# A change to a kernel

A Trainium2 kernel in Tile. Each change is traced through the code before it is run; then its result is given, and at the end why.

## The inputs

From the reference program:

~~~python
D_MODEL = 2048
BATCH = 1
SEQ = 256
DEPTH = 2
N_MIXERS = 2
N_ATTN = (DEPTH + 1) // 2
N_HGRN = DEPTH // 2
ATTN_HEAD_DIM = 64
ATTN_HEADS = D_MODEL // ATTN_HEAD_DIM
ATTN_KV_HEADS = ATTN_HEADS // 8
ATTN_GROUP = ATTN_HEADS // ATTN_KV_HEADS
WINDOW = 128
BLOCK = 128
ATTN_Q_DIM = ATTN_HEADS * ATTN_HEAD_DIM
ATTN_KV_DIM = ATTN_KV_HEADS * ATTN_HEAD_DIM
ATTN_IN_DIM = ATTN_Q_DIM + 2 * ATTN_KV_DIM
ATTN_SCALE = 1.0 / math.sqrt(ATTN_HEAD_DIM)
HGRN_EXPAND = 128
HGRN_HEADS = D_MODEL // HGRN_EXPAND
HGRN_DK = HGRN_EXPAND
HGRN_DV = D_MODEL // HGRN_HEADS
HGRN_FDIM = HGRN_HEADS * HGRN_DK
HGRN_IDIM = HGRN_HEADS * HGRN_DV
HGRN_IN_DIM = 2 * HGRN_FDIM + 2 * HGRN_IDIM
HGRN_SCALE = 1.0 / math.sqrt(HGRN_DK)
CHUNK = 64
D_FF = 4 * D_MODEL
N_MOD = 6
EPS = 1e-6
kernel_name = "hybrid_swa_hgrn2_block"
_first_inputs = setup_inputs
_narrow_inputs = setup_inputs
~~~

The reference program's inputs, by name, type and shape:

~~~text
x: float32 [1, 256, 2048]
c: float32 [1, 2048]
mod_w: float32 [2, 2048, 12288]
mod_b: float32 [2, 12288]
norm_mix: float32 [2, 2048]
norm_mlp: float32 [2, 2048]
attn_w_in: float32 [1, 2048, 2560]
attn_w_out: float32 [1, 2048, 2048]
attn_q_gain: float32 [1, 64]
attn_k_gain: float32 [1, 64]
attn_sinks: float32 [1, 32]
hgrn_w_in: float32 [1, 2048, 8192]
hgrn_w_out: float32 [1, 2048, 2048]
hgrn_o_gain: float32 [1, 16, 128]
hgrn_lb_logits: float32 [2, 2048]
mlp_w1: float32 [2, 2048, 8192]
mlp_w2: float32 [2, 8192, 2048]
~~~

## The kernel

This version passes the check below. Parts that the changes do not touch are left out, as marked.

~~~python
from contextlib import ExitStack
import concourse.bass as bass
import concourse.tile as tile
from concourse import mybir
from concourse._compat import with_exitstack
# ... lines 6 to 11 stand in the diff
P = 128
T = 256
D = 2048
KB = 16
F = 8192
NCHUNK = F // D
EPS = 1e-6
HEADS = 32
HD = 64
NQ = 16
HG = 16
NRAW = 5
LAG = 2
DT = 3
DV = 1
UN = 3
NB = 3
NW = 5
NCST = 553
LEAD = 2
# ... lines 32 to 37 stand in the diff
    def __getattr__(self, name):
        fn = getattr(self.engine, name)
        def call(*args, **kw):
            r = fn(*args, **kw)
            if self.pin and self.last:
                self.tc.add_manual_dep(
                    r.ins, self.last[-1],
# ... lines 45 to 50 left out
def trunk(ctx, tc, a, out):
    nc = tc.nc
    dve, act, sp, pool_q = nc.vector, nc.scalar, nc.sync, nc.gpsimd
    last = []
    pe, pep = Queue(tc, nc.tensor, last, False), Queue(tc, nc.tensor, last, True)
    const = ctx.enter_context(tc.tile_pool(name="const", bufs=1))
# ... lines 57 to 59 left out
    psum = ctx.enter_context(tc.tile_pool(name="psum", bufs=1, space=bass.MemoryType.PSUM))
    cst = const.tile([P, NCST], F32, tag="cst", name="cst")
    sp.dma_start(out=cst, in_=a["cst"])
    cond = const.tile([P, D], F32, tag="cond", name="cond")
    xt = [xpool.tile([P, 4, T], F32, tag=f"x{k}", name=f"x{k}") for k in range(4)]
    X = [xt[k // 4][:, k % 4, :] for k in range(KB)]
    col = iter(range(0, NCST))
    def part(n):
        c = next(col)
        for _ in range(n - 1):
            next(col)
        return cst[:, c:c + n]
    ccol, ident = part(KB), part(P)
    sel = cst[:, KB + P:KB + P + 32]
    part(2)
    quad, kq, ogain = part(1), part(2), part(HG)
    sink, nslope, slope2, inv = part(HEADS), part(HEADS), part(HEADS), part(4)
    lbl = part(2 * HG).rearrange("p (a b) -> p a b", a=2)
    gains = part(4 * KB).rearrange("p (a b) -> p a b", a=4)
    modb = part(192).rearrange("p (a b) -> p a b", a=2)
# ... lines 80 to 83 left out
    mods = const.tile([P, 2, 96], F32, tag="mods", name="mods")
    cth = const.tile([P, KB], F32, tag="cth", name="cth")
    act.activation(out=cth, in_=ccol, func=AF.Tanh, scale=0.5)
    dve.tensor_scalar(out=cth, in0=cth, scalar1=0.5, scalar2=0.5, op0=ALU.mult, op1=ALU.add)
    dve.tensor_tensor(out=ccol, in0=ccol, in1=cth, op=ALU.mult)
    for i in range(4):
        cd = tmp.tile([P, 4, P], F32, tag="w", name="cd", bufs=3)
# ... lines 91 to 97 stand in the diff
    om = const.tile([P, HG], F32, tag="om", name="om")
    l0, l1 = lbl[:, 0, :], lbl[:, 1, :]
    dve.tensor_tensor(out=om, in0=l0, in1=l1, op=ALU.max)
    dve.tensor_tensor(out=l0, in0=l0, in1=om, op=ALU.subtract)
    dve.tensor_tensor(out=l1, in0=l1, in1=om, op=ALU.subtract)
    act.activation(out=lbl, in_=lbl, func=AF.Exp)
    dve.tensor_tensor(out=om, in0=l0, in1=l1, op=ALU.add)
# ... lines 105 to 107 left out
    dve.tensor_tensor(out=lb, in0=l0, in1=l1, op=ALU.add)
    dve.tensor_tensor(out=lb, in0=lb, in1=l0, op=ALU.subtract)
    dve.tensor_scalar(out=om, in0=lb, scalar1=-1.0, scalar2=1.0, op0=ALU.mult, op1=ALU.add)
    def rsqrt(v, y, t, b):
        dve.tensor_scalar(out=y.bitcast(I32), in0=v.bitcast(I32), scalar1=-0.5,
                          scalar2=float(0x5F3759DF), op0=ALU.mult, op1=ALU.add)
        dve.tensor_scalar(out=b, in0=v, scalar1=-0.5, scalar2=None, op0=ALU.mult)
        for _ in range(3):
            dve.tensor_tensor(out=t, in0=y, in1=y, op=ALU.mult)
            dve.tensor_tensor(out=t, in0=t, in1=b, op=ALU.mult)
            dve.scalar_tensor_tensor(out=y, in0=t, scalar=1.5, in1=y, op0=ALU.add, op1=ALU.mult)
    seq = []
    wpos = []
    def put(items, mod_items=(), per=None):
        mod_items = list(mod_items)
        n = len(items)
        done = 0
        for i, it in enumerate(items):
            want = -(-len(mod_items) * (i + 1) // n) if per is None else min(len(mod_items), per(i))
            while done < want:
                seq.append(mod_items[done])
                done += 1
            wpos.append(len(seq))
            seq.append(("w", len(wpos) - 1, it))
        seq.extend(mod_items[done:])
    def mods_of(l, which, k0=0, n=KB):
        return [("m", l, which * 16 + j) for j in range(k0, k0 + n)]
    def two(l, w1, w2, k0, n):
        return [e for p in zip(mods_of(l, w1, k0, n), mods_of(l, w2, k0, n)) for e in p]
    def gsets(sets_, s0=0):
        return [("g", l, w * 16 + k, q, a["mod_g"][s0 + s, q])
                for s, (l, w, k) in enumerate(sets_) for q in range(4)]
    SH1, SC1, G1, SH2, SC2, G2 = range(6)
# ... lines 141 to 155 stand in the diff
    NO = len(order)
    while late:
# ... lines 158 to 165 stand in the diff
        if c > 0:
            rest += [a["mlp1a"][(c - 1) * 16 + n] for n in range(16)]
        rest += [a["mlp2"][0, n * NCHUNK + c] for n in range(16)]
    put(rest, mods_of(0, G2) + two(1, SC1, SH1, 0, KB) + mods_of(1, G1),
        per=lambda i: max(0, i - 16) * 64 // 84)
    put([a["hin"][i] for i in range(64)], two(1, SC2, SH2, 0, KB),
        per=lambda i: max(0, i - 4) * 32 // 56)
    put([a["hout"][n] for n in range(16)])
# ... lines 174 to 177 left out
    put(rest, mods_of(1, G2), per=lambda i: max(0, i - 8) // 4)
    raws = {}
    st = {"load": 0, "prep": 0, "w": 0, "hold": False}
    W = {}
    ready = set()
    def load_to(p):
        while st["load"] <= p and st["load"] < len(seq):
            e = seq[st["load"]]
            r = wpool.tile([P, D], F32, tag="raw", name="raw", bufs=NRAW)
            sp.dma_start(out=r, in_=a["mod_w"][e[1], e[2]] if e[0] == "m" else e[-1])
            raws[st["load"]] = r
            st["load"] += 1
# ... lines 190 to 197 stand in the diff
        if e[0] == "m":
            dve.tensor_tensor_reduce(out=r, in0=r, in1=cond, scale=1.0, scalar=0.0,
# ... lines 200 to 206 stand in the diff
                part = r[:, i * (D // 2):(i + 1) * (D // 2)]
                wh = wpool.tile([P, D // 2], F32R, tag="wh", name="wh")
                wl = wpool.tile([P, D // 2], F32R, tag="wl", name="wl")
                act.copy(out=wh, in_=part)
                dve.tensor_tensor(out=wl, in0=part, in1=wh.bitcast(F32), op=ALU.subtract)
                W[e[1]].append((wh, wl))
# ... lines 213 to 219 stand in the diff
        gv = st["gv"]
        for k in range(4):
            pe.matmul(gv[32 * k:32 * k + 32, :], lhsT=cst[:, 4 * q + k:4 * q + k + 32],
                      rhs=r[:, k * 2 * T:(k + 1) * 2 * T], start=(q == 0), stop=(q == 3))
        if q == 3:
            row = wt(2 * T)
            act.copy(out=row, in_=gv)
            def fin():
                tp = psum.tile([P, 4, P], F32, tag="sp", name="gt", bufs=2)
                for j in range(4):
                    pep.transpose(tp[:, j, :], row[:, j * P:(j + 1) * P], ident)
                dve.tensor_reduce(out=mods[:, l, col:col + 4],
                                  in_=tp.rearrange("p j (g c) -> p j g c", c=32)[:, :, :, 0],
                                  axis=AX.X, op=ALU.add)
                ready.update((l, col + j) for j in range(4))
            later(2, fin)
    def prep_mods(l, which, upto=KB):
        while any((l, which * 16 + k) not in ready for k in range(upto)):
            if any(e[0] == "m" and e[1:] == (l, which * 16 + k) or e[0] == "g" and e[1] == l
                   and 0 <= which * 16 + k - e[2] < 4
                   for k in range(upto) for e in seq[st["prep"]:]):
                prep_one()
            else:
                hook()
    class Feed:
        def __init__(self, l, half, rbs):
            self.a, self.k, self.H = (l, half, rbs), 0, []
        def poll(self, upto=KB):
            l, half, rbs = self.a
            while self.k < upto and all((l, w * 16 + self.k + j) in ready for j in range(2)
                                        for w in ((SH1, SC1) if half == 0 else (SH2, SC2))):
                mod_prep(l, half, self.k, 2)
                for j in range(2):
                    self.H.append(make_h(l, half, rbs, self.k + j, 0))
                self.k += 2
        def need(self, upto):
            while self.k < upto:
                l, half, _ = self.a
                sh, sc = (SH1, SC1) if half == 0 else (SH2, SC2)
# ... lines 259 to 261 left out
    def ahead(extra, must=True):
        w = min(st["w"] + extra, len(wpos) - 1)
        while st["prep"] <= wpos[w]:
            if seq[st["prep"]][0] != "w" and st["hold"] and not must:
                break
            prep_one()
    bg = []
    bgst = {"slot": 0, "n": 0}
    def later(delay, fn):
        bg.append((bgst["slot"] + delay, bgst["n"], fn))
        bgst["n"] += 1
        bg.sort(key=lambda e: (e[0], e[1]))
    def hook():
        bgst["slot"] += 1
        while bg and bg[0][0] <= bgst["slot"]:
            bg.pop(0)[2]()
    def flush():
        while bg:
# ... lines 280 to 286 stand in the diff
        return wh[:, c], wl[:, c]
    def mm_std(op, evac, count=1, fold=False):
        keys = list(range(st["w"], st["w"] + count))
        ahead(count - 1)
        pss = [mmtile() for _ in keys]
        for kb in range(KB):
            while op[kb] is None:
                fill[0]()
            for i, key in enumerate(keys):
# ... lines 296 to 302 left out
                if (kb * count + i) % 4 == 3:
                    hook()
# ... lines 305 to 307 left out
        st["w"] += count
        ahead(LAG - 1, False)
    def three(ps, wh, wl, o, first, last):
        pe.matmul(ps, lhsT=wh, rhs=o[:, :T], start=first, stop=False)
        pe.matmul(ps, lhsT=wh, rhs=o[:, T:2 * T], start=False, stop=False)
        pe.matmul(ps, lhsT=wl, rhs=o[:, :T], start=False, stop=last)
    def mm_u(op, evac):
        key = st["w"]
        ahead(0)
        ps = mmtile()
        for kb in range(KB):
            wh, wl = wtile(key, kb)
            u_step(ps, wh, wl, op[kb], kb == 0, kb == KB - 1)
            if kb % 4 == 3:
                hook()
        sc = tmp.tile([P, 1], F32, tag="swc", name="swc", bufs=4)
        dve.tensor_reduce(out=sc, in_=ps[:, T:T + 2], axis=AX.X, op=ALU.add)
        evac(ps[:, :T], sc)
        W.pop(key)
        st["w"] += 1
        ahead(LAG - 1, False)
    def mm_uhalf(op, evac):
        key = st["w"]
        ahead(0)
        for i in range(2):
            ps = mmtile()
            wh, wl = W[key][i]
            for k in range(KH):
                c = slice(k * P, (k + 1) * P)
                u_step(ps, wh[:, c], wl[:, c], op[k], k == 0, k == KH - 1)
                if k % 4 == 3:
                    hook()
            evac(i, ps)
        W.pop(key)
        st["w"] += 1
# ... lines 343 to 347 left out
    def mm_half(op, half, evac):
        key = st["w"]
        ahead(0)
        ps = mmtile()
        for u in range(2):
            wh, wl = W[key][u]
            for k in range(KH):
                three(ps[:, u * T:(u + 1) * T], wh[:, k * P:(k + 1) * P], wl[:, k * P:(k + 1) * P],
                      op[half * KH + k], k == 0, k == KH - 1)
                if k % 4 == 3:
                    hook()
        evac(ps)
        W.pop(key)
        st["w"] += 1
        ahead(LAG - 1, False)
    def mm_quarter(op, k0, natural, evacs):
        key = st["w"]
        ahead(0)
        for j in range(2):
            ps = mmtile()
            wh, wl = W[key][j]
            if natural[j]:
                for k in range(4):
                    v_step(ps, wh, wl, k, op[k0 + k], k == 0, k == 3)
                    if k % 2 == 1:
                        hook()
            else:
                for u in range(2):
                    for k in range(4):
                        c = slice((4 * u + k) * P, (4 * u + k + 1) * P)
# ... lines 378 to 402 left out
    def wt(cols=T, name="w"):
        return tmp.tile([P, cols], F32, tag="w", name=name, bufs=3)
    def total(ps, out_t):
        t = wt()
        act.copy(out=t, in_=ps[:, T:])
        dve.tensor_tensor(out=out_t, in0=ps[:, :T], in1=t, op=ALU.add)
    def hilo(opt, src_t):
        act.copy(out=opt[:, :T], in_=src_t)
        dve.tensor_tensor(out=opt[:, T:2 * T], in0=src_t, in1=opt[:, :T].bitcast(F32), op=ALU.subtract)
    nstate = {}
    def norm_first():
        ss = psum.tile([P, T], F32, tag="pv", name="ss", bufs=1)
        for kb in range(KB):
            sq = wt()
# ... lines 417 to 420 left out
        act.copy(out=nstate["ss"], in_=ss)
        return norm_finish(quad)
    def norm_add(kb):
# ... lines 424 to 427 left out
        sq = wt()
        act.activation(out=sq, in_=X[kb], func=AF.Square)
        dve.tensor_tensor(out=nstate["ss"], in0=nstate["ss"], in1=sq, op=ALU.add)
    def norm_rstd(sumcol=ones[:, :1]):
        ss = psum.tile([P, 2], F32, tag="sp", name="sst", bufs=2)
# ... lines 433 to 436 left out
        dve.tensor_scalar(out=sm[:, 0:2], in0=ss, scalar1=1.0 / D, scalar2=EPS,
                          op0=ALU.mult, op1=ALU.add)
        rsqrt(sm[:, 0:2], sm[:, 2:4], sm[:, 4:6], sm[:, 6:8])
        dg = tmp.tile([P, T], F32, tag="dg", name="dg", bufs=1)
        for b in range(2):
            dve.tensor_scalar(out=dg[:, b * P:(b + 1) * P], in0=ident, scalar1=sm[:, 2 + b:3 + b],
                              scalar2=None, op0=ALU.mult)
        nstate["dg"] = dg
    def norm_bcast():
        rb = psum.tile([P, T], F32, tag="sp", name="rb", bufs=2)
        pe.matmul(rb, lhsT=ones, rhs=nstate["dg"], start=True, stop=True)
        rbs = tmp.tile([P, T], F32, tag="rbs", name="rbs", bufs=1)
        act.copy(out=rbs, in_=rb)
# ... lines 450 to 453 left out
    gsc = const.tile([P, 4, KB], F32, tag="gsc", name="gsc")
    def mod_bias(l, which, k0=0, n=KB):
        s = mods[:, l, which * 16 + k0: which * 16 + k0 + n]
        dve.tensor_tensor(out=s, in0=s, in1=modb[:, l, which * 16 + k0: which * 16 + k0 + n],
                          op=ALU.add)
    def mod_prep(l, half, k0=0, n=KB):
        sh, sc = (SH1, SC1) if half == 0 else (SH2, SC2)
# ... lines 461 to 463 left out
        dve.scalar_tensor_tensor(out=gsc[:, g, k0:k0 + n],
                                 in0=mods[:, l, sc * 16 + k0: sc * 16 + k0 + n], scalar=1.0,
                                 in1=gains[:, g, k0:k0 + n], op0=ALU.add, op1=ALU.mult)
    def make_h(l, half, rbs, kb, s):
        sh = SH1 if half == 0 else SH2
        g = l * 2 + half
        t = tmp.tile([P, T], F32, tag="ht", name="ht", bufs=2)
        dve.scalar_tensor_tensor(out=t, in0=X[kb], scalar=gsc[:, g, kb:kb + 1], in1=rbs,
# ... lines 472 to 475 left out
        dve.scalar_tensor_tensor(out=h[:, T:2 * T], in0=t, scalar=shc, in1=h[:, :T].bitcast(F32),
                                 op0=ALU.add, op1=ALU.subtract)
# ... lines 478 to 481 left out
    def make_u(l, half, kb):
        g = gsc[:, l * 2 + half, kb:kb + 1]
        u = optile(sets[0], kb)
        act.activation(out=u[:, :T], in_=X[kb], func=AF.Copy, scale=g)
        act.copy(out=u[:, T:T + 2], in_=ustate["sw"][:, kb, :].bitcast(F32))
        dve.scalar_tensor_tensor(out=u[:, T + 2:], in0=X[kb], scalar=g, in1=u[:, :T].bitcast(F32),
                                 op0=ALU.mult, op1=ALU.subtract)
        return u
    def start_u(l, half, n=KB):
        sh = SH1 if half == 0 else SH2
        c = mods[:, l, sh * 16: sh * 16 + n]
        sw = tmp.tile([P, KB, 2], F32R, tag="sw", name="swt", bufs=1)
        act.copy(out=sw[:, :n, 0], in_=c)
        dve.tensor_tensor(out=sw[:, :n, 1], in0=c, in1=sw[:, :n, 0].bitcast(F32), op=ALU.subtract)
# ... lines 496 to 498 left out
    def resid(l, which, n, ps):
        dve.scalar_tensor_tensor(out=X[n], in0=ps[:, :T], scalar=mods[:, l, which * 16 + n: which * 16 + n + 1],
                                 in1=X[n], op0=ALU.mult, op1=ALU.add)
# ... lines 502 to 507 left out
    def finish_x(n):
        if ustate["next"] is not None and n < ustate["lim"]:
            ustate["U"][n] = make_u(*ustate["next"], n)
        if n < KB - 1:
            later(2, lambda: norm_add(n))
        elif ustate["next"] is None:
            norm_add(n)
    for _ in range(2):
        prep_one()
    rbs = norm_first()
    feed = Feed(0, 0, rbs)
    feed.need(4)
    H = feed.H
# ... lines 521 to 531 stand in the diff
                                 op0=ALU.mult, op1=ALU.mult)
        sl = [slice(hh * HD, (hh + 1) * HD) for hh in range(2)]
        cut = [slice(0, P), slice(P, 384)]
        qts = {}
        rq = {}
        kdone, probs, turned = [], {}, {}
        nsink = sink
        dve.tensor_scalar(out=nsink, in0=sink, scalar1=-1.0, scalar2=None, op0=ALU.mult)
        def flat(t):
            return t.rearrange("p a b -> p (a b)")
        def head_rstd(sqs, mul):
            ss = psum.tile([P, T], F32, tag="sp", name="ssq", bufs=2)
            for u, sq in enumerate(sqs):
                pep.matmul(ss[32 * u:32 * u + 32, :], lhsT=sel, rhs=sq, start=True, stop=True)
            n = 32 * len(sqs)
            sc = wt()
            act.copy(out=sc[:n], in_=ss[:n])
            box = {}
            def fin():
# ... lines 551 to 557 stand in the diff
                        out=v[:, 0, :m].rearrange("p (u b h) -> p u b h", b=2, h=2)[:, :, b, :],
                        in0=tp[:, b, :n].rearrange("p (u c) -> p u c", c=32)[:, :, :2],
                        scalar=HD * EPS, in1=mul.rearrange("p (u h) -> p u h", h=2),
                        op0=ALU.add, op1=ALU.mult)
# ... lines 562 to 567 stand in the diff
            sq = wt(2 * T)
            act.activation(out=sq, in_=ks, func=AF.Square)
            def f1():
# ... lines 571 to 655 stand in the diff
            for hh in range(2):
                pt = psum.tile([P, 384], F32, tag="sp", name="pt", bufs=2)
                for i in range(3):
                    pep.transpose(pt[:, i * P:(i + 1) * P], Ls[hh][:, i * P:(i + 1) * P], ident)
                PT = tmp.tile([P, 384], F32, tag="ht", name="PT", bufs=2)
                act.copy(out=PT, in_=pt)
                PTs.append(PT)
            turned[n] = PTs
        def pair_v(n):
            g, PTs = n // 4, turned.pop(n)
            pv = psum.tile([P, T], F32, tag="pv", name="pv", bufs=1)
            vc = slice(g * HD, (g + 1) * HD)
            for hh in range(2):
                pep.matmul(pv[sl[hh], :], lhsT=vnat[:, 0, vc], rhs=PTs[hh][:, :T],
                          start=True, stop=False)
            for hh in range(2):
                pep.matmul(pv[sl[hh], P:], lhsT=vnat[:, 1, vc], rhs=PTs[hh][:, T:],
# ... lines 673 to 676 left out
        parts = [optile("o", p if p < 2 else p + 6, F32)[:, :2 * T] for p in range(10)]
        steps = [0]
        wo = {"k": 0}
        def wo_step():
            k = wo["k"]
            if k == 0:
                wo["ps"] = [mmtile() for _ in range(2)]
            if k % 4 == 0:
                ahead(0)
                wo["w"] = W.pop(st["w"])
                st["w"] += 1
            wh, wl = wo["w"][k % 4 // 2]
            for u in range(4):
                c = slice((k % 2 * 4 + u) * P, (k % 2 * 4 + u + 1) * P)
# ... lines 691 to 693 left out
        def step():
            s_ = steps[0]
            steps[0] += 1
            hook()
# ... lines 698 to 701 left out
            if s_ < 16:
                while s_ // 2 not in rq or not kdone:
                    hook()
                pair(s_)
            if s_ >= 9:
                for _ in range(2):
# ... lines 708 to 715 stand in the diff
                dve.tensor_tensor(out=parts[p], in0=ps, in1=parts[p], op=ALU.add)
            return f
        def first_part(p):
            return lambda ps: act.copy(out=parts[p], in_=ps)
        def done_part(p):
            def f(ps):
                if p == 0:
                    evac_k(ps, parts[0])
                elif p == 1:
                    dve.tensor_tensor(out=flat(vnat), in0=ps, in1=parts[1], op=ALU.add)
                else:
                    evac_q(p - 2, ps, parts[p])
            return f
        for s_, fin_part in enumerate((first_part, add_part, add_part, done_part)):
            feed.need(4 * s_ + 4)
            st["hold"] = s_ == 3
            ahead(LAG - 1, False)
            for e in range(5):
                mm_quarter(H, 4 * s_, (False, e == 0), (fin_part(2 * e), fin_part(2 * e + 1)))
                feed.poll()
                for _ in range(SE if s_ == 3 and e > EE else 0):
                    step()
                ahead(LAG - 1, False)
        while wo["k"] < KB:
            step()
        st["hold"] = False
# ... lines 742 to 747 left out
    def open_mlp(mp, A, relu2):
        for n in range(4):
            finish_x(n)
        parts, H, box = [], [None] * KB, {}
        sums = mp.tile([P, KB], F32, tag="sums", name="sums")
# ... lines 753 to 757 left out
        def s1():
            norm_rstd()
            later(NB, s2)
        def s0():
            norm_add(KB - 1)
            later(1, s1)
        def res(n):
            mm_std(O, evac_res(0, G1, n), fold=True)
            if n == KB - 1:
                later(1, s0)
        for i, (kind, n) in enumerate(order):
            if i == NO:
                prep_mods(0, SC2, KH)
                prep_mods(0, SH2, KH)
                mod_prep(0, 1, 0, KH)
                start_u(0, 1, KH)
                U = ustate["U"]
                for k in range(KH):
# ... lines 776 to 779 left out
            part = mp.tile([P, 2 * T], F32, tag=f"acc{n}", name=f"part{n}")
            parts.append(part)
            def keep(u, ps):
                c = 2 * n + u
                dve.tensor_reduce(out=sums[:, c:c + 1], in_=ps[:, T:T + 2], axis=AX.X, op=ALU.add)
                act.copy(out=part[:, u * T:(u + 1) * T], in_=ps[:, :T])
            mm_uhalf(U, keep)
        while "rbs" not in box:
            hook()
        ustate["next"], ustate["lim"] = None, KB
        sets.reverse()
        for k in range(KH, KB, 2):
            prep_mods(0, SC2, k + 2)
            prep_mods(0, SH2, k + 2)
# ... lines 794 to 796 left out
        for p in range(8):
            t2 = wt(2 * T)
            dve.tensor_tensor(out=t2.rearrange("p (a b) -> p a b", b=T),
                              in0=parts[p].rearrange("p (a b) -> p a b", b=T),
                              in1=box["rbs"].unsqueeze(1).to_broadcast([P, 2, T]), op=ALU.mult)
# ... lines 802 to 811 left out
    def mlp_layer(l, H, last):
        mp_name = f"mlp{l}"
        with tc.tile_pool(name=mp_name, bufs=1) as mp:
# ... lines 815 to 820 left out
            def relu2(A, n, t):
                dve.scalar_tensor_tensor(out=t, in0=t, scalar=0.0, in1=t, op0=ALU.max, op1=ALU.mult)
                A[n] = optile(sets[1], n)
                hilo(A[n], t)
            def evac1(A, n):
                def f(ps):
                    t = wt()
                    total(ps, t)
                    relu2(A, n, t)
                return f
            def evac2(c, n, fold):
                def f(ps):
# ... lines 833 to 836 left out
                    if not fold:
                        t = wt()
                        act.copy(out=t, in_=ps[:, T:])
                        dve.tensor_tensor(out=acc[n], in0=acc[n], in1=t, op=ALU.add)
                    dve.tensor_tensor(out=acc[n], in0=ps[:, :T], in1=acc[n], op=ALU.add)
                    if c == NCHUNK - 1:
                        dve.scalar_tensor_tensor(
                            out=X[n], in0=acc[n], scalar=mods[:, l, G2 * 16 + n: G2 * 16 + n + 1],
                            in1=X[n], op0=ALU.mult, op1=ALU.add)
                        if last:
                            act.dma_start(out=out[n], in_=X[n])
# ... lines 848 to 850 left out
            for c in range(NCHUNK):
                A = [None] * KB
                n0 = 0
                if c == 0 and l == 0:
                    H = open_mlp(mp, A, relu2)
                    n0 = 16
                elif c == 0:
                    H, n0 = start_phase(l, 1, UN,
                                        lambda i: mp.tile([P, T], F32, tag=f"ud{i}", name=f"ud{i}"),
                                        A.__setitem__)
                    for n in range(n0):
                        t = A[n]
                        dve.scalar_tensor_tensor(out=t, in0=t, scalar=0.0, in1=t,
                                                 op0=ALU.max, op1=ALU.mult)
                        A[n] = optile(sets[1], n)
                        hilo(A[n], t)
                for n in range(n0, 16):
                    mm_std(H, evac1(A, n))
# ... lines 869 to 876 left out
                for n in range(16):
                    fold = c == NCHUNK - 1 and n == 15
                    mm_std(A, evac2(c, n, fold), fold=fold)
            flush()
    def start_phase(l, half, count, alloc, sink):
# ... lines 882 to 885 left out
        def more_h(n):
            for k in range(len(H), min(KB, n)):
                H.append(make_h(l, half, box["rbs"], k, 0))
        def s2():
            box["rbs"] = norm_bcast()
        def s1():
            norm_rstd()
            later(NB, s2)
        def s0():
            norm_add(KB - 1)
            later(1, s1)
        later(1, s0)
        def evac():
            while done:
# ... lines 900 to 902 left out
                dve.tensor_scalar(out=t, in0=t, scalar1=sc, scalar2=None, op0=ALU.add)
                sink(i, t)
        for i in range(count):
            mm_u(U, lambda ps, sc: done.append((i, ps, sc)))
            if i > 0:
                evac()
                more_h(6 * i)
        more_h(KB)
        return H, count
    mlp_layer(0, None, False)
    hpool = ctx.enter_context(ExitStack())
    hp = hpool.enter_context(tc.tile_pool(name="hgrn", bufs=1))
# ... lines 915 to 921 stand in the diff
    fk, gts, vns, cur = {}, {}, {}, {}
    def htile(name, bufs=1, cols=T):
        return hp.tile([P, cols], F32, tag=name, name=name, bufs=bufs)
    def c4(t):
        return t.rearrange("p (c s) -> p c s", s=64)
    def c2(t):
        return t.rearrange("p (c s) -> p c s", s=P)
    def f_tile(h):
# ... lines 930 to 932 left out
        c = slice((h % 2) * T, (h % 2 + 1) * T)
# ... lines 934 to 938 left out
    def evac_f(h):
        fl, kk = cur["fl"], cur["kk"]
        if h % 2 == 1:
            act.activation(out=fl, in_=fl, func=AF.Sigmoid)
            for j in (h - 1, h):
                dve.tensor_scalar(out=fk[j][0], in0=fk[j][0], scalar1=om[:, j:j + 1],
                                  scalar2=lb[:, j:j + 1], op0=ALU.mult, op1=ALU.add)
            dve.tensor_scalar(out=kk, in0=fl, scalar1=-1.0, scalar2=1.0, op0=ALU.mult, op1=ALU.add)
            act.activation(out=fl, in_=fl, func=AF.Ln)
            for j in (h - 1, h):
                for b in range(2):
                    blk = fk[j][0][:, b * P:(b + 1) * P]
                    dve.tensor_tensor_scan(out=blk, data0=ones, data1=blk, initial=0.0,
                                           op0=ALU.mult, op1=ALU.add)
    def evac_g(h):
        g = gts[h]
        th = wt()
        act.activation(out=th, in_=g, func=AF.Tanh, scale=0.5)
        dve.scalar_tensor_tensor(out=g, in0=th, scalar=1.0, in1=g, op0=ALU.add, op1=ALU.mult)
        dve.tensor_scalar(out=g, in0=g, scalar1=0.5, scalar2=ogain[:, h:h + 1],
                          op0=ALU.mult, op1=ALU.mult)
    def evac_hq(h, ps):
        q = htile("q", 1)
        total(ps, q)
        th = wt()
        act.activation(out=th, in_=q, func=AF.Tanh, scale=0.5)
        dve.scalar_tensor_tensor(out=q, in0=th, scalar=1.0, in1=q, op0=ALU.add, op1=ALU.mult)
# ... lines 966 to 971 left out
        dve.tensor_tensor(out=c4(bp), in0=c4(b), in1=c4(b)[:, :, 31:32].to_broadcast([P, 4, 64]),
                          op=ALU.subtract)
        dve.tensor_tensor(out=c2(bx), in0=c2(b), in1=c2(b)[:, :, 63:64].to_broadcast([P, 2, P]),
                          op=ALU.subtract)
        act.activation(out=qa, in_=bp, func=AF.Exp)
        act.activation(out=ka, in_=bp, func=AF.Exp, scale=-1.0)
        act.activation(out=c2(bx)[:, :, :64], in_=c2(bx)[:, :, :64], func=AF.Exp, scale=-1.0)
        act.activation(out=c2(bx)[:, :, 64:], in_=c2(bx)[:, :, 64:], func=AF.Exp)
        act.activation(out=kd, in_=b[:, :P], func=AF.Exp, scale=-1.0, bias=b[:, P - 1:P])
        act.activation(out=qb, in_=b[:, P:], func=AF.Exp)
# ... lines 982 to 989 left out
        later(5, lambda: stage1(h, qa, ka, bx, kd, qb))
    def stage1(h, qa, ka, bx, kd, qb):
        A = aps[h % 2]
        tp = psum.tile([P, P], F32, tag="sp", name="tp", bufs=2)
        pep.transpose(tp, kd, ident)
        for b in range(2):
            for c in (2 * b, 2 * b + 1):
                r0, c0 = (c % 2) * 64, c * 64
                pep.matmul(A[r0:r0 + 32, c0:c0 + 64], lhsT=ka[:, c0:c0 + 32], rhs=qa[:, c0:c0 + 64],
                          start=True, stop=True)
                pep.matmul(A[r0 + 32:r0 + 64, c0 + 32:c0 + 64], lhsT=ka[:, c0 + 32:c0 + 64],
                          rhs=qa[:, c0 + 32:c0 + 64], start=True, stop=True)
            pep.matmul(A[:64, b * P + 64:(b + 1) * P], lhsT=bx[:, b * P:b * P + 64],
                      rhs=bx[:, b * P + 64:(b + 1) * P], start=True, stop=True)
        kt = htile("kt", 1, P)
        act.copy(out=kt, in_=tp)
        dve.copy_predicated(at[h % 2], cmask, A)
        later(2, lambda: stage2(h, kt, qb))
    def stage2(h, kt, qb):
        vn = vns[h // 2]
        vc = slice((h % 2) * P, (h % 2 + 1) * P)
        up = psum.tile([P, P], F32, tag="sp", name="up", bufs=2)
        pep.matmul(up, lhsT=kt, rhs=vn[:, 0, vc], start=True, stop=True)
        S = htile("S", 1, P)
        act.copy(out=S, in_=up)
        on = psum.tile([P, 2, P], F32, tag="pv", name="on", bufs=1)
        A = at[h % 2]
        for b in range(2):
            pep.matmul(on[:, b, :], lhsT=A[:, b * P:(b + 1) * P], rhs=vn[:, b, vc],
                      start=(b == 0), stop=False)
        later(1, lambda: stage3(h, on, qb, S))
    def stage3(h, on, qb, S):
        pep.matmul(on[:, 1, :], lhsT=qb, rhs=S, start=False, stop=True)
        sm = tmp.tile([P, 8], F32, tag="hsm", name="hsm", bufs=2)
        ob = tmp.tile([P, T], F32, tag="rbs", name="ob", bufs=1)
        for b in range(2):
            act.activation(out=ob[:, b * P:(b + 1) * P], in_=on[:, b, :], func=AF.Square,
                           accum_out=sm[:, b:b + 1])
        dve.tensor_scalar(out=sm[:, 0:2], in0=sm[:, 0:2], scalar1=1.0 / P, scalar2=EPS,
                          op0=ALU.mult, op1=ALU.add)
        rsqrt(sm[:, 0:2], sm[:, 2:4], sm[:, 4:6], sm[:, 6:8])
        for b in range(2):
            act.activation(out=ob[:, b * P:(b + 1) * P], in_=on[:, b, :], func=AF.Copy,
                           scale=sm[:, 2 + b:3 + b])
        later(12, lambda: stage4(h, ob))
    def stage4(h, ob):
        ot = psum.tile([P, T], F32, tag="sp", name="ot", bufs=2)
        for b in range(2):
            pep.transpose(ot[:, b * P:(b + 1) * P], ob[:, b * P:(b + 1) * P], ident)
# ... lines 1039 to 1051 left out
    for i in range(n0, 64):
# ... lines 1053 to 1061 left out
        elif r == 4:
            mm_v(H, 1, ps, False, True)
            vn = hp.tile([P, 2, T], F32, tag="vn", name="vn", bufs=2)
            act.copy(out=vn.rearrange("p a b -> p (a b)"), in_=ps)
# ... lines 1066 to 1070 left out
    prep_mods(1, SH2)
    prep_mods(1, SC2)
# ... lines 1073 to 1082 left out
def layout(inputs):
    import numpy as np
    def units(w, nk):
        k, n = w.shape
        u = w.reshape(nk, KB, P, n // P, P).transpose(3, 0, 2, 1, 4)
        return np.ascontiguousarray(u.reshape((n // P) * nk, P, D))
    f = np.float32
    i = {k: np.asarray(v) for k, v in inputs.items()}
    r = {}
    r["x"] = np.ascontiguousarray(i["x"][0].T.reshape(4, 4, P, T).transpose(0, 2, 1, 3))
# ... lines 1093 to 1099 stand in the diff
        n = u.shape[0]
        v = u.reshape(n // 2, 2, P, 2, D // 2).transpose(3, 0, 2, 1, 4)
        return np.ascontiguousarray(v.reshape(2, n // 2, P, D))
    def vpairs(w):
        v = w.reshape(2, KB // 2, P, w.shape[1] // T, T).transpose(3, 0, 2, 1, 4)
        return np.ascontiguousarray(v.reshape(-1, 2, P, D))
    win = i["attn_w_in"][0]
    ku, qu, wv = units(win[:, D:D + T], 1), units(win[:, :D], 1), win[:, D + T:]
    def quarter(k0):
        c = slice(k0 * P, (k0 + 4) * P)
        kv = [*ku[:, :, c], wv[k0 * P:(k0 + 4) * P].reshape(4, P, T).transpose(1, 0, 2).reshape(P, 4 * T)]
        q = qu[:, :, c].reshape(4, 4, P, 4 * P).transpose(0, 2, 1, 3).reshape(4, P, D)
        return np.concatenate([np.concatenate(kv, 1)[None], q], 0)
    r["ainq"] = np.stack([quarter(k0) for k0 in range(0, KB, 4)])
    wo = i["attn_w_out"][0]
    r["aoutk"] = np.ascontiguousarray(
# ... lines 1116 to 1123 left out
    r["hin"] = np.stack(hs)
# ... lines 1125 to 1127 left out
    r["mlp1a"] = np.ascontiguousarray(m1[16:])
    r["mlp1b"] = units(i["mlp_w1"][1], 1)
    r["mlp2"] = np.stack([units(i["mlp_w2"][l], NCHUNK) for l in range(2)])
    kg, qg = i["attn_k_gain"][0], i["attn_q_gain"][0]
    sel = np.zeros((P, 2), f)
    sel[:HD, 0] = 1
    sel[HD:, 1] = 1
    slope = 2.0 ** (-8.0 * np.arange(1, HEADS + 1) / HEADS)
    rows = np.concatenate([i["attn_sinks"][0], (-slope).astype(f), (slope * slope / HD).astype(f),
                           np.full(4, 1.0 / HD, f)])
    cst = [i["c"].reshape(KB, P).T, np.eye(P, dtype=f), sel,
           (np.arange(P) % 32 == 0).astype(f).reshape(P, 1),
           np.stack([np.concatenate([kg, kg]), np.concatenate([qg, qg])], 1),
           i["hgrn_o_gain"][0].T,
           np.broadcast_to(rows, (P, rows.size)),
# ... lines 1143 to 1145 left out
    r["cst"] = np.concatenate(cst, 1)
    q = np.arange(P)[:, None]
    s = np.arange(P)[None, :]
    ok = s <= q
    cur = np.where(ok, -(q - s), -1e38)
    prev = np.where(s > q, -(q + P - s), -1e38)
    r["dist"] = np.concatenate([prev, cur], 1).astype(f)
    cm = np.arange(P)[:, None] <= np.arange(P)[None, :]
    r["cmask"] = np.concatenate([cm, cm], 1).astype(np.int32)
    return r
def kernel(**inputs):
    import numpy as np
# ... lines 1158 to 1170 left out
    o = np.asarray(res.results[0]["out_dram"]).reshape(D, T)
    return np.ascontiguousarray(o.T).reshape(1, T, D)
~~~

## The check

Each version is built for the chip and then run in the instruction-level simulator with its race detector on. The run must end, and the outputs must be finite and agree with the reference within bounds. A version can fail by a data race, a semaphore race, a deadlock, NaN or inf, wrong values, a read of memory that it has not written, or a refusal by the build. The simulator fills memory that was never written with NaN and refuses most reads of bytes that still belong to an earlier tile. Tile gives a tile its slot at its first write; tiles of one tag take their slots in the order in which the code first writes them, while other ready work may be reordered; a deadlock over slots is found when the kernel is built.

## Change 1, to the kernel above

~~~diff
--- before.py
+++ after.py
@@ -6,6 +6,7 @@
 F32 = mybir.dt.float32
 F32R = mybir.dt.float32r
 I32 = mybir.dt.int32
+BF16 = mybir.dt.bfloat16
 AF = mybir.ActivationFunctionType
 ALU = mybir.AluOpType
 AX = mybir.AxisListType
@@ -32,6 +33,7 @@
 GPS = 2
 EE = 1
 SE = 3
+GD = 2
 class Queue:
     def __init__(self, tc, engine, last, pin):
         self.tc, self.engine, self.last, self.pin = tc, engine, last, pin
@@ -91,7 +93,7 @@
         for j in range(4):
             dve.tensor_scalar(out=cd[:, j, :], in0=ident, scalar1=ccol[:, 4 * i + j:4 * i + j + 1],
                               scalar2=None, op0=ALU.mult)
-        cb = psum.tile([P, 2 * T], F32, tag="mm", name="cb", bufs=3)
+        cb = psum.tile([P, 2 * T], F32, tag="mm", name="cb", bufs=5)
         pe.matmul(cb, lhsT=ones, rhs=cd, start=True, stop=True)
         act.copy(out=cond[:, i * 2 * T:(i + 1) * 2 * T], in_=cb)
     lb = const.tile([P, HG], F32, tag="lb", name="lb")
@@ -141,15 +143,13 @@
     KH = KB // 2
     gsh = gsets([(0, SH1, 4 * c) for c in range(4)])
     gga = gsets([(0, G1, 4 * c) for c in range(4)], 4)
-    gsc, gsf = gsets([(0, SC2, 0)], 8), gsets([(0, SH2, 0)], 9)
     seq += gsh[:4] + mods_of(0, SC1, 0, 4)
     for c in range(3):
         nxt = [e for p in zip(gsh[4 * c + 4:4 * c + 8], mods_of(0, SC1, 4 * c + 4, 4)) for e in p]
         put([a["ainq"][c, i] for i in range(5)], nxt, per=lambda i: 2 * i)
-    gga += gsc
-    put([a["ainq"][3, i] for i in range(5)] + [a["aoutk"][i] for i in range(4)], gga,
-        per=lambda i: (0, 0, 0, 3, 6, 9, 11, 13, 17)[i])
-    m2 = gsf + two(0, SC2, SH2, 4, 4)
+    both = [e for p in zip(gga, two(0, SC2, SH2, 0, KH)) for e in p]
+    put([a["ainq"][3, i] for i in range(5)] + [a["aoutk"][i] for i in range(4)], both,
+        per=lambda i: (0, 0, 0, 6, 12, 18, 22, 26, 32)[i])
     order = [("o", n) for n in range(4, 12)]
     late = [("o", n) for n in range(12, 16)]
     half1 = [("u", n) for n in range(8)]
@@ -158,8 +158,7 @@
         order += [late.pop(0), half1.pop(0)]
     order += half1
     put([a["aout"][n - 4] if k == "o" else a["m1h"][0, n] for k, n in order],
-        m2 + two(0, SC2, SH2, KH, KH),
-        per=lambda i: min(len(m2), 2 * i) if i <= NO else len(m2) + 2 * (i - NO))
+        two(0, SC2, SH2, KH, KH), per=lambda i: i)
     put([a["m1h"][1, i] for i in range(8)])
     rest = []
     for c in range(NCHUNK):
@@ -190,8 +189,13 @@
     load_to(1)
     for k in range(4):
         sp.dma_start(out=xt[k], in_=a["x"][k])
+    pend = []
+    def refill():
+        load_to(min(pend + [st["prep"]]) + NRAW - 1)
     def prep_one():
         p = st["prep"]
+        while pend and p >= pend[0] + NRAW:
+            hook()
         load_to(p)
         e = seq[p]
         r = raws.pop(p)
@@ -200,7 +204,12 @@
                                      op0=ALU.mult, op1=ALU.add,
                                      accum_out=mods[:, e[1], e[2]:e[2] + 1])
         elif e[0] == "g":
-            gemv(*e[1:4], r)
+            pend.append(p)
+            def run():
+                gemv(*e[1:4], r)
+                pend.remove(p)
+                refill()
+            later(GD, run)
         else:
             W[e[1]] = []
             for i in range(2):
@@ -213,7 +222,7 @@
         st["prep"] += 1
         if e[0] == "m":
             ready.add(e[1:])
-        load_to(p + NRAW)
+        refill()
     def gemv(l, col, q, r):
         if q == 0:
             st["gv"] = mmtile()
@@ -280,7 +289,7 @@
             hook()
     fill = [hook]
     def mmtile():
-        return psum.tile([P, 2 * T], F32, tag="mm", name="mm", bufs=3)
+        return psum.tile([P, 2 * T], F32, tag="mm", name="mm", bufs=5)
     def wtile(key, kb):
         wh, wl = W[key][kb // KH]
         c = slice((kb % KH) * P, (kb % KH + 1) * P)
@@ -521,11 +530,13 @@
     ahead(LAG - 1, False)
     O = [None] * KB
     with tc.tile_pool(name="attn", bufs=2) as ap:
-        dist = ap.tile([P, T], F32, tag="dist", name="dist", bufs=1)
-        pool_q.dma_start(out=dist, in_=a["dist"])
-        kz = [ap.tile([P, 2, T], F32, tag=f"kz{g}", name=f"kz{g}", bufs=1) for g in range(4)]
-        for t in kz:
-            dve.memset(t, 0.0)
+        distf = wt()
+        pool_q.dma_start(out=distf, in_=a["dist"])
+        distb = ap.tile([P, 2, T], BF16, tag="dist", name="distb", bufs=1)
+        act.copy(out=distb, in_=distf.unsqueeze(1).to_broadcast([P, 2, T]))
+        identb = ap.tile([P, P], BF16, tag="identb", name="identb", bufs=1)
+        act.copy(out=identb, in_=ident)
+        kz = [ap.tile([P, T], F32, tag=f"kz{g}", name=f"kz{g}", bufs=1) for g in range(4)]
         vnat = ap.tile([P, 2, T], F32, tag="vnat", name="vnat", bufs=1)
         kqs = ap.tile([P, 1], F32, tag="kqs", name="kqs", bufs=1)
         dve.scalar_tensor_tensor(out=kqs, in0=kq[:, 0:1], scalar=HD ** -0.5, in1=kq[:, 1:2],
@@ -551,7 +562,7 @@
                 tp = psum.tile([P, 2, P], F32, tag="sp", name="sst", bufs=2)
                 for b in range(2):
                     pep.transpose(tp[:, b, :n], sc[:n, b * P:(b + 1) * P], ident[:n, :n])
-                v = ap.tile([P, 4, 8], F32, tag="qw", name="qw", bufs=9)
+                v = ap.tile([P, 4, 16], F32, tag="qw", name="qw", bufs=2)
                 m = 2 * n // 16
                 for b in range(2):
                     dve.scalar_tensor_tensor(
@@ -562,6 +573,16 @@
                 rsqrt(v[:, 0, :m], v[:, 1, :m], v[:, 2, :m], v[:, 3, :m])
                 return v[:, 1, :]
             return fin
+        def widen(r, k):
+            rx = wt(2 * T)
+            pool_q.tensor_copy(out=rx.rearrange("p (c d) -> p c d", d=HD),
+                               in_=r[:, 8 * k:8 * k + 8].unsqueeze(2).to_broadcast([P, 8, HD]))
+            return rx
+        def spread(rx):
+            rb = psum.tile([P, 2 * T], F32, tag="sp", name="rbk", bufs=2)
+            for i in range(4):
+                pep.transpose(rb[:, i * P:(i + 1) * P], rx[:, i * P:(i + 1) * P], ident)
+            return rb
         def evac_k(ps, part):
             ks = part
             dve.tensor_tensor(out=ks, in0=ps, in1=part, op=ALU.add)
@@ -571,85 +592,83 @@
                 fin = head_rstd([sq[:, u * T:(u + 1) * T] for u in range(2)], inv)
                 later(1, lambda: f2(fin))
             def f2(fin):
-                r = fin()
-                rx = wt(2 * T)
-                dve.tensor_copy(out=rx.rearrange("p (c d) -> p c d", d=HD),
-                                in_=r[:, :8].unsqueeze(2).to_broadcast([P, 8, HD]))
+                rx = widen(fin(), 0)
                 later(1, lambda: f3(rx))
             def f3(rx):
-                rb = psum.tile([P, 2 * T], F32, tag="sp", name="rbk", bufs=2)
-                for i in range(4):
-                    pep.matmul(rb[:, i * P:(i + 1) * P], lhsT=rx[:, i * P:(i + 1) * P], rhs=ident,
-                              start=True, stop=True)
+                rb = spread(rx)
                 kn = wt(2 * T).rearrange("p (a b) -> p a b", b=T)
                 dve.scalar_tensor_tensor(out=flat(kn), in0=ks, scalar=kqs[:, 0:1], in1=rb,
                                          op0=ALU.mult, op1=ALU.mult)
                 for g in range(4):
                     j, hh = divmod(g, 2)
-                    act.copy(out=kz[g][sl[hh], hh, :], in_=kn[sl[hh], j, :])
-                    pool_q.dma_start(out=kz[g][sl[1 - hh], 1 - hh, :], in_=kn[sl[hh], j, :])
+                    act.copy(out=kz[g][sl[hh], :], in_=kn[sl[hh], j, :])
+                    pool_q.dma_start(out=kz[g][sl[1 - hh], :], in_=kn[sl[hh], j, :])
                 kdone.append(True)
             later(1, f1)
+        sqs = []
         def evac_q(i, ps, part):
-            while i > 0 and i - 1 not in rq:
-                hook()
-            qt = part
-            dve.tensor_tensor(out=qt, in0=ps, in1=part, op=ALU.add)
+            dve.tensor_tensor(out=part, in0=ps, in1=part, op=ALU.add)
             sq = wt(2 * T)
-            act.activation(out=sq, in_=qt, func=AF.Square)
+            act.activation(out=sq, in_=part, func=AF.Square)
             for u in range(2):
-                qts[2 * i + u] = qt[:, u * T:(u + 1) * T]
-            sqs = [sq[:, u * T:(u + 1) * T] for u in range(2)]
+                qts[2 * i + u] = part[:, u * T:(u + 1) * T]
+                sqs.append(sq[:, u * T:(u + 1) * T])
+            if i % 2 == 0:
+                return
+            four = sqs[:]
+            sqs.clear()
             def f1():
-                fin = head_rstd(sqs, slope2[:, 4 * i:4 * i + 4])
+                fin = head_rstd(four, slope2[:, 4 * i - 4:4 * i + 4])
                 later(1, lambda: f2(fin))
             def f2(fin):
-                rq[i] = fin()
+                r = fin()
+                rxs = [widen(r, k) for k in range(2)]
+                later(1, lambda: f3(rxs, 0))
+                later(2, lambda: f3(rxs, 1))
+            def f3(rxs, k):
+                rb = spread(rxs[k])
+                q = parts[i + 1 + k]
+                dve.tensor_tensor(out=q, in0=q, in1=rb, op=ALU.mult)
+                rq[i - 1 + k] = True
             later(1, f1)
         def pair(n):
-            g, r = n // 4, n % 2
+            g = n // 4
             qt = qts.pop(n)
-            S1 = psum.tile([P, 2, T], F32, tag="sA", name="S1", bufs=2)
-            S0 = psum.tile([P, 2, P], F32, tag="sA", name="S0", bufs=2)
-            pep.matmul(S0, lhsT=qt[:, :P], rhs=kz[g][:, :, :P], start=True, stop=True)
-            pep.matmul(S1, lhsT=qt[:, P:], rhs=kz[g], start=True, stop=True)
+            S1 = psum.tile([P, 2, T], F32, tag="mm", name="S1", bufs=5)
+            S0 = psum.tile([P, 2, P], F32, tag="mm", name="S0", bufs=5)
+            for S, d, qc, kc in ((S0, distb[:, :, P:], slice(0, P), slice(0, P)),
+                                 (S1, distb, slice(P, T), slice(0, T))):
+                pep.matmul(S, lhsT=identb, rhs=d, start=True, stop=False)
+                for hh in range(2):
+                    pep.matmul(S[:, hh, :], lhsT=qt[sl[hh], qc], rhs=kz[g][sl[hh], kc],
+                               start=False, stop=(hh == 1))
             Ss = [S0, S1]
             sm = ap.tile([P, 5, 4], F32, tag="asm", name="asm", bufs=4)
             m, nm, es, l, ri = (sm[:, i, :] for i in range(5))
             Ls = [optile(sets[0], (2 * n + hh) % KB, F32)[:, :384] for hh in range(2)]
-            for hh in range(2):
-                for b in range(2):
-                    c = 4 * r + 2 * b + hh
-                    dve.scalar_tensor_tensor(out=Ls[hh][:, cut[b]], in0=Ss[b][:, hh, :],
-                                             scalar=rq[n // 2][:, c:c + 1], in1=dist[:, P * (1 - b):],
-                                             op0=ALU.mult, op1=ALU.add)
-                    dve.tensor_reduce(out=m[:, 2 * hh + b:2 * hh + b + 1], in_=Ls[hh][:, cut[b]],
-                                      axis=AX.X, op=ALU.max)
             def heads(t):
                 return t.rearrange("p (h b) -> p h b", b=2)
             def per_head(t):
                 return t[:, 2 * n:2 * n + 2].unsqueeze(2).to_broadcast([P, 2, 2])
+            for b in range(2):
+                dve.tensor_reduce(out=heads(m)[:, :, b], in_=Ss[b], axis=AX.X, op=ALU.max)
             dve.tensor_tensor(out=heads(nm), in0=heads(m), in1=per_head(nslope), op=ALU.mult)
             dve.tensor_tensor(out=heads(nm), in0=heads(nm), in1=per_head(nsink), op=ALU.min)
-            dve.tensor_tensor(out=heads(es), in0=heads(nm), in1=per_head(nsink), op=ALU.subtract)
-            act.activation(out=es, in_=es, func=AF.Exp)
+            pool_q.tensor_tensor(out=heads(es), in0=heads(nm), in1=per_head(nsink), op=ALU.subtract)
             for hh in range(2):
                 for b in range(2):
                     i = 2 * hh + b
-                    act.activation(out=Ls[hh][:, cut[b]], in_=Ls[hh][:, cut[b]], func=AF.Exp,
+                    act.activation(out=Ls[hh][:, cut[b]], in_=Ss[b][:, hh, :], func=AF.Exp,
                                    scale=2.0 ** (-8.0 * (2 * n + hh + 1) / HEADS),
                                    bias=nm[:, i:i + 1], accum_out=l[:, i:i + 1])
+            act.activation(out=es, in_=es, func=AF.Exp)
             dve.tensor_tensor(out=l, in0=l, in1=es, op=ALU.add)
             dve.reciprocal(out=ri, in_=l)
             for hh in range(2):
                 for b in range(2):
                     i = 2 * hh + b
-                    if b == 0:
-                        act.activation(out=Ls[hh][:, cut[b]], in_=Ls[hh][:, cut[b]], func=AF.Copy,
-                                       scale=ri[:, i:i + 1])
-                    else:
-                        dve.tensor_scalar(out=Ls[hh][:, cut[b]], in0=Ls[hh][:, cut[b]],
-                                          scalar1=ri[:, i:i + 1], scalar2=None, op0=ALU.mult)
+                    pool_q.tensor_scalar(out=Ls[hh][:, cut[b]], in0=Ls[hh][:, cut[b]],
+                                         scalar1=ri[:, i:i + 1], scalar2=None, op0=ALU.mult)
             probs[n] = Ls
         def pair_t(n):
             PTs, Ls = [], probs.pop(n)
@@ -708,8 +727,9 @@
                     if wo["k"] <= min(KB - 1, s_ - 5):
                         wo_step()
             hook()
-            if seq[st["prep"]][0] != "w":
-                prep_one()
+            for _ in range(2):
+                if seq[st["prep"]][0] != "w":
+                    prep_one()
             ahead(0, False)
         def add_part(p):
             def f(ps):
@@ -915,7 +935,7 @@
     cmask = hp.tile([P, T], I32, tag="cmask", name="cmask")
     pool_q.dma_start(out=cmask, in_=a["cmask"])
     at = [hp.tile([P, T], F32, tag=f"at{i}", name=f"at{i}") for i in range(2)]
-    aps = [psum.tile([P, T], F32, tag="sA", name="A", bufs=2) for _ in range(2)]
+    aps = [psum.tile([P, T], F32, tag="mm", name="A", bufs=5) for _ in range(2)]
     for t in at + aps:
         dve.memset(t, 0.0)
     O = [None] * KB
@@ -1093,7 +1113,7 @@
     def gset(col):
         g = i["mod_w"][0][:, col * P:(col + 4) * P].reshape(4, 4, P, 2 * T)
         return g.transpose(0, 2, 1, 3).reshape(4, P, D)
-    r["mod_g"] = np.stack([gset(c) for c in (0, 4, 8, 12, 32, 36, 40, 44, 64, 48)])
+    r["mod_g"] = np.stack([gset(c) for c in (0, 4, 8, 12, 32, 36, 40, 44)])
     r["mod_w"] = np.ascontiguousarray(i["mod_w"].transpose(0, 2, 1).reshape(2, 96, P, D))
     gs = np.stack([i["norm_mix"][0], i["norm_mlp"][0], i["norm_mix"][1], i["norm_mlp"][1]])
     def halves(u):
~~~

### Trace

1. Hunks in order.
- `BF16` and `GD = 2` are added.
- `cb` and `mmtile`: PSUM tag "mm" goes from 3 to 5 bufs.
- Schedule: `gsc`/`gsf` sets go; SC2/SH2 columns 0..7 become "m" entries zipped with `gga`.
- `pend`, `refill`: `gemv` is deferred by 2 hook slots; tag "raw" loads are bounded by the oldest pending entry.
- `distf` (tag "w"), `distb`, `identb` (bf16) are new; `kz[g]` shrinks to `[P, T]` and loses its memset.
- `qw` becomes `[P, 4, 16]`, bufs 2.
- `widen` (GpSimd copy) and `spread` (PE transposes, tag "sp") are new.
- `evac_k` fills both halves of `kz[g]`.
- `evac_q` batches two `sq` tiles (tag "w") and scales `parts` in place.
- `pair`: `S0`, `S1` move to tag "mm", are seeded by a matmul and accumulated per head; some elementwise work moves to GpSimd.
- `step` may call `prep_one` twice.
- `aps` move from "sA" to "mm".
- `mod_g` shrinks to 8 sets.

2. PSUM space. Before: mm 3 + sp 2 + pv 1 + sA 2 = 8 banks. After: mm 5 + sp 2 + pv 1 = 8. `S1` is 2×256×4 = 2048 bytes, one bank. In the HGRN phase two `aps` hold slots and 3 remain for `mmtile`, the earlier count.

3. Schedule. `both` has 16 + 16 = 32 entries and `per` ends at 32. `gsets` indexes `mod_g` 0..3 and 4..7, inside 8 sets. `order` has 8 + 8 + 4 = 20 items; `per=i` places all 16 mods by i = 16. The name `gsc` was rebound later and loses nothing.

4. Deferred `gemv`. `e`, `r`, `p` are locals of each `prep_one` call, so the closure is right. With entry p pending, `refill` loads up to p+4, five tiles for `NRAW = 5`. `load_to(p)` is guarded by `while pend and p >= pend[0] + NRAW: hook()`. Equal delays keep q = 0..3 in order. `prep_mods` falls to `hook()` once no entry remains, which runs the pending `run` and `fin`.

5. New operands. `widen`, `es` and the probability scaling on GpSimd touch SBUF only. `tensor_reduce` and the Exp read PSUM from VectorE and ScalarE, one PSUM input each. `-1e38` fits bf16, and distances up to 127 are exact in it. The scale is below 1, so Exp of a masked entry gives 0. `kz[g]` is written whole: `act.copy` one half, the DMA the other. With four squares `n = 128`, `m = 16`, matching the 16 columns of `v`; `mul` has 8 columns, `[P, 4, 2]`. The column order (u, b, h) gives `widen(r, k)` columns 8k..8k+7 for `parts[i + 1 + k]`; for i = 1 these are `parts[2]`, `parts[3]`, the tiles of q groups 0 and 1.

6. Accumulation bits in `pair`. `matmul(S, lhsT=identb, rhs=d, start=True)` clears the bank on all four quadrants and sets the bits on every column of `S`. Both head matmuls use `start=False` and add onto the distances. The values are the same as the old `score·rq + dist`.

7. Row tiles in `pair`. Head 0 reads `qt[0:64]`, `kz[g][0:64]`; head 1 reads partitions 64..127. The Trainium skill, "TensorE: Matmul & The Clock Gate", states that the row of the tile position comes from the operands' start partition and that matmuls on different row groups overlap in time. So hh = 0 is row tile 0 and hh = 1 is row tile 64. Both write `S[:, hh, :]`: 128 partitions, columns of one tile, one bank. For `S0` these are bytes 0..511 and 512..1023; for `S1` bytes 0..1023 and 1024..2047. Does anything separate them? They are consecutive in the `for hh` loop. `pep` adds a manual dependency on the last PE instruction; its class is in lines left out. Two TensorE instructions on one tile get queue order only under Tile, which does not cover these different row tiles in one bank. The Trainium skill, "PSUM — Partial Sum Buffer", says different row tiles cannot access one bank at the same time, that software must synchronise them, and that disjoint columns still collide. The old code avoided this with zero-padded `kz` and one K = 128 matmul. No printed line waits for completion between the two. This is a bank conflict at `pair(0)`, at run time.

8. Tag "w", 3 slots, in `evac_q`. Trip e = 1 of `s_ == 3`: `done_part(2)` writes sq0 and returns; `done_part(3)` writes sq1 and queues f1 one slot later. Two slots are held until `head_rstd` reads them. `evac_k` ran at e = 0: f1, f2, f3 at consecutive hooks, and e = 1 has several hooks before its first evacuation (natural is false; the hook lines there are left out). Its `rx` and `kn` are released by readers that depend on neither sq. A `gemv` `row` can take the third slot; its `fin` comes two slots later and needs only PE transposes.

9. Does f1 close a cycle? `head_rstd` issues four `pep.matmul` reading sq0, sq1, and then `sc = wt()`. The matmuls need an "sp" slot and no "w" slot, so both sq free and `sc` gets one. If a `row` was written between sq1 and f1 with the tag full, it waits for f1's matmuls, which do not depend on it through pinned PE order unless its `fin` precedes them; `fin` is queued later.

10. f2. `fin()` transposes `sc`, then rx0 and rx1 are written, held until slots +1 and +2. A third tile in between is served by the remaining slot. A fourth, such as the next sq0 and sq1, waits for f3's `spread`. `spread` is pinned after earlier PE work only, and "sp" slots. The next `evac_q` comes a whole `mm_quarter` half later, after that half's hooks. No certain cycle follows from the printed lines.

11. Tag "mm" in attention. `wo["ps"]` holds 2 slots from `s_ >= 9`. Steps inside the e loop run for e = 2, 3, 4, three each, so s_ = 0..8; `wo_step` starts after the last `mm_quarter`. Then 2 (wo) + 1 (`gv`) + 2 (`S0`, `S1`) = 5. The next pair waits for the Exp reads of the previous pair, which need no later PE work. The count fits exactly.

12. Trace-time wait `while s_ // 2 not in rq: hook()`. After e = 2, steps 0..2 need rq[0], rq[1], queued at e = 1. After e = 3, steps 3..5 need rq[2], from i = 3, evacuated at e = 2. After e = 4, steps 6..8 need rq[4], from i = 5 at e = 3. All are queued before they are awaited. `qw` with 2 bufs is released by `widen`.

13. Weighing. Space, indices, written-bits and values close. Slot cycles are tight in steps 8 to 11, but none is shown. The same-bank writes from row tiles 0 and 64 occur in every `pair`, on every schedule, with no printed wait. The expected first failure is a PSUM bank conflict in `pair(0)`.

Verdict before the run: it fails with a data race (chance of passing: 30 in 100).

### Result

The version failed with a data race.

~~~text
PsumBankConflict: PSUM bank conflict (core 0): PE WRITE(S0_1744) and the earlier PE WRITE(S0_1744) both use PSUM bank 4, partitions 0-31, and nothing orders them: the earlier instruction is PE instruction #996 and engine PE is only synchronized with PE instructions through #985. PSUM collision: two Tensor Engine matmuls from different row tiles (stationary operands at SBUF partitions 0 and 64, tiling mode 64x128) write the same PSUM bank quadrant (partitions 0-127 and 0-127) without ordering. The PE array runs different row tiles of one tiling mode concurrently; on trn2 this is NRT error 1004 (PSUM_COLLISION) at 4 or more fp32 columns per matmul and silently wrong sums at 1-2 columns.
Prior Instruction I-1746 :  PE Matmult out=[dt.float32@S0_1744_set:[[256, 128], [1, 128]]] in=[dt.float32@kz0_319_set:[[256, 64], [1, 128]], dt.float32@o8_329_set:[[514, 64], [1, 128]]] start_tensor_calc=False stop_tensor_calc=False tile_size=(64, 128) tile_position=(0, 0)  update:S[PE_49]+=2
Current Instruction I-1747 :  PE Matmult wait:S[DMASW1_49]>=16 out=[dt.float32@S0_1744_set+128:[[256, 128], [1, 128]]] in=[dt.float32@kz0_319_set+16384:[[256, 64], [1, 128]], dt.float32@o8_329_set+32896:[[514, 64], [1, 128]]] start_tensor_calc=False stop_tensor_calc=True tile_size=(64, 128) tile_position=(64, 0)  update:S[PE_49]++1
~~~

## Trying a fix

Step 7 found this fault: I-1746 is the `hh` = 0 matmul at row position 0 and I-1747 the `hh` = 1 matmul at 64, both into bank 4 of `S0`. Giving each head its own bank separates them; `S1` has the same slip and is mended too.

~~~diff
--- before.py
+++ after.py
@@ -635,13 +635,11 @@
             g = n // 4
             qt = qts.pop(n)
-            S1 = psum.tile([P, 2, T], F32, tag="mm", name="S1", bufs=5)
-            S0 = psum.tile([P, 2, P], F32, tag="mm", name="S0", bufs=5)
-            for S, d, qc, kc in ((S0, distb[:, :, P:], slice(0, P), slice(0, P)),
-                                 (S1, distb, slice(P, T), slice(0, T))):
-                pep.matmul(S, lhsT=identb, rhs=d, start=True, stop=False)
-                for hh in range(2):
-                    pep.matmul(S[:, hh, :], lhsT=qt[sl[hh], qc], rhs=kz[g][sl[hh], kc],
-                               start=False, stop=(hh == 1))
-            Ss = [S0, S1]
+            Ss = [psum.tile([P, 384], F32, tag="mm", name="S", bufs=5) for _ in range(2)]
+            for S in Ss:
+                pep.matmul(S, lhsT=identb, rhs=flat(distb)[:, P:], start=True, stop=False)
+            for hh in range(2):
+                for b in range(2):
+                    pep.matmul(Ss[hh][:, cut[b]], lhsT=qt[sl[hh], b * P:(b + 1) * P],
+                               rhs=kz[g][sl[hh], :(b + 1) * P], start=False, stop=(b == 1))
             sm = ap.tile([P, 5, 4], F32, tag="asm", name="asm", bufs=4)
             m, nm, es, l, ri = (sm[:, i, :] for i in range(5))
@@ -652,5 +650,8 @@
                 return t[:, 2 * n:2 * n + 2].unsqueeze(2).to_broadcast([P, 2, 2])
             for b in range(2):
-                dve.tensor_reduce(out=heads(m)[:, :, b], in_=Ss[b], axis=AX.X, op=ALU.max)
+                for hh in range(2):
+                    i = 2 * hh + b
+                    dve.tensor_reduce(out=m[:, i:i + 1], in_=Ss[hh][:, cut[b]],
+                                      axis=AX.X, op=ALU.max)
             dve.tensor_tensor(out=heads(nm), in0=heads(m), in1=per_head(nslope), op=ALU.mult)
             dve.tensor_tensor(out=heads(nm), in0=heads(nm), in1=per_head(nsink), op=ALU.min)
@@ -659,5 +660,5 @@
                 for b in range(2):
                     i = 2 * hh + b
-                    act.activation(out=Ls[hh][:, cut[b]], in_=Ss[b][:, hh, :], func=AF.Exp,
+                    act.activation(out=Ls[hh][:, cut[b]], in_=Ss[hh][:, cut[b]], func=AF.Exp,
                                    scale=2.0 ** (-8.0 * (2 * n + hh + 1) / HEADS),
                                    bias=nm[:, i:i + 1], accum_out=l[:, i:i + 1])
~~~

Row tiles 0 and 64 now write separate banks. Each `S` takes 384 × 4 = 1536 bytes, so a pair still holds two "mm" slots. Columns 128..511 of the flattened `distb` are current, previous, current, matching `cut`; one seed sets every written-bit. The main risk is a later fault that this one hid, in the deferred `gemv` or the GpSimd work. Chance of passing: 83 in 100.

The patched version passed the check.

The run confirms that separate banks end the conflict and that no fault hidden behind it fails the check; the patched version was not run on a chip. The patch cures the fault without an added wait, and the two row tiles may still overlap. It gives up the change's merged `tensor_reduce` over both heads: four reductions per pair in place of two. The printed code shows no other place to mend.

## Why change 1 failed

The rule that decides the case comes from the Trainium skill, "PSUM — Partial Sum Buffer": different row tiles may not access one bank at the same time, and software must synchronise them. Before the change, zero-padded `kz` and one 128-row matmul over both heads protected these lines.

A chip would be harmed too: at 128 fp32 columns per matmul, that gives error 1004 (not run on a chip).

The trace in hindsight. Step 7 decided it, and its row tiles and shared bank held. The first run settles that the `pep` dependency gives no completion wait between the two matmuls.

Steps 8 and 10 rested on left-out hook placement in `mm_quarter`. The failing version had already been built and reached PE instruction #996, so the build found no slot deadlock over "w" or "mm". The patched version keeps two "mm" slots per pair and passes, so neither the slot cycles weighed in steps 8 to 11 nor the values of step 6 brought a second fault.

To carry over. Disjoint columns of one tile and issue order on the PE queue do not separate them.
